# A change to a kernel

A Trainium2 kernel in raw Bass. Each change is traced through the code before it is run; then its result is given, and at the end why.

## The inputs

From the reference program:

~~~python
D_MODEL = 2048
BATCH = 1
SEQ = 512
DEPTH = 1
DEC_BATCH = 1
DEC_SEQ = 64
PAST_LEN = 512
CHUNK = 64
HEAD_DIM = 128
D_A = D_MODEL // 2
N_BLOCKS_A = D_A // HEAD_DIM
H_B = D_MODEL // 4 // HEAD_DIM
H_C = D_MODEL // 4 // HEAD_DIM
D_B = H_B * HEAD_DIM
D_C = H_C * HEAD_DIM
D_MIX = D_A + D_B + D_C
CONV_W = 4
LRU_C = 8.0
N_PREV_CHUNKS = 8
BAND = N_PREV_CHUNKS * CHUNK
REL_CLIP = 256
N_REL = 2 * REL_CLIP + 1
D_FF = 4 * D_MODEL
D_IN = 2 * D_A + 3 * D_B + 3 * D_C + H_C
SPLITS = (D_A, 2 * D_A, 2 * D_A + D_B, 2 * D_A + 2 * D_B, 2 * D_A + 3 * D_B,
          2 * D_A + 3 * D_B + D_C, 2 * D_A + 3 * D_B + 2 * D_C, 2 * D_A + 3 * D_B + 3 * D_C)
ALPHA = (2 * DEPTH) ** 0.25
BETA = (8 * DEPTH) ** -0.25
Q_BLOCK = 128
SCALE = HEAD_DIM ** -0.5
LN_EPS = 1e-5
NEG = -1e30
kernel_name = "hybrid_streaming_encoder_step"
~~~

## The kernel

This version passes the check below. Parts that the changes do not touch are left out, as marked.

~~~python
import concourse.bass as bass
from concourse import mybir
from contextlib import ExitStack
F32, F32R = mybir.dt.float32, mybir.dt.float32r
ALU, ACT, AX = mybir.AluOpType, mybir.ActivationFunctionType, mybir.AxisListType
D, SEQ, DEC, PAST, HD, DA, DFF = 2048, 512, 64, 512, 128, 1024, 8192
TOK, HALF = SEQ + DEC, (SEQ + DEC) // 2
KT = D // 128
NA = DA // 128
NH = 4
CONV = 4
NREL, CLIP = 513, 256
# ... lines 13 to 17 left out
UK, UC = 8, 256
N_IB, N_I = 10, 20
IN_A = ((0, 0), (0, 1), (1, 0), (1, 1)) + tuple((j, g) for g in range(2, 8) for j in range(2)) + ((0, 8), (0, 9), (1, 8), (1, 9))
I_SNAP, I_C00, I_SIG, I_POST, I_COMBO, I_F = N_IB, N_IB, 3 * N_IB, 5 * N_IB, 4, 5
# ... lines 22 to 28 left out
N_SUPER, N_BLOCK = 3, 4
U_SUPER = 7 * N_BLOCK
N_O2, N_1A, N_1B, N_S = 2 * G_O2, 2 * G_1A, 2 * G_1B, 2 * G_S
N_F = N_S + N_SUPER * U_SUPER
N_E = N_F + 5 + 4 * N_BLOCK
# ... lines 34 to 39 left out
LOADS_F = LOADS_S + 3 * N_SUPER
POSTS_F = 6 * (N_ALL - N_BLOCK) + 6
C_O1 = 0
C_O2 = C_O1 + 8
SHIFT = (8, -8)
P_BANK = (6, 7, 4, 5, 6)
# ... lines 46 to 53 stand in the diff
CW = 580
S_AT = SEQ + CONV - 1
S_LEN = [128, 256, 384, SEQ, PAST + DEC]
S_OFF = [0, 128, 384, 768, 1280]
S_ALL = sum(S_LEN)
BW = 640
REV = BW - 1 - CLIP
# ... lines 61 to 68 stand in the diff
            return ctx.enter_context(nc.sbuf_tensor(name, shape, dt))
        def sem(name):
            return ctx.enter_context(nc.semaphore(name))
        class Region:
            def __init__(self):
                self.stack = ExitStack()
            def sb(self, name, shape, dt=F32):
                return self.stack.enter_context(nc.sbuf_tensor(name, shape, dt))
# ... lines 77 to 81 left out
        ident = sb("ident", [128, 128])
        ones = sb("ones", [128, 128])
# ... lines 84 to 87 left out
        last = sb("last", [128, 64])
        sb("behind_last", [64, 128])
        eps = sb("eps", [128, 1])
# ... lines 91 to 95 left out
        RST = sb("row_rstd", [128, 6])
# ... lines 97 to 102 left out
        M = r.sb("band_bias", [128, NH, BW])
        r.close()
        r = Region()
        BF = r.sb("fox_bias", [128, S_ALL])
# ... lines 107 to 112 left out
        CQ = [r.sb(f"c_tile{q}", [128, 2, HALF]) for q in range(2)]
# ... lines 114 to 116 left out
        ST = r.sb("row_stats", [128, 6, 8, 6])
# ... lines 118 to 120 left out
        A10_0, A11_0, A10_1F, SIG2F = (r.sb(n, [128, UK, UC]) for n in ("a10_even", "a11_even", "a10_odd_last", "sigma_last"))
        r.close()
        r = Region()
        E4 = r.sb("x1_e4", [128, KT, TOK], F32R)
# ... lines 125 to 131 stand in the diff
        r.close()
        R = sb("resid", [128, KT, TOK])
        r = Region()
        YH = r.sb("y_hi", [128, KT, TOK], F32R)
# ... lines 136 to 144 left out
        HE6, HB01, HE1 = (r.sb(f"h_{n}", [128, UK, HALF]) for n in ("e6", "b01", "e1"))
        r.close()
        r = Region()
        GR, BR, GQ = r.sb("ln2_g_rows", [128, D]), r.sb("ln2_b_rows", [128, D]), r.sb("ln2_g_quarters", [128, QC4])
# ... lines 149 to 167 left out
        YL = r.sb("y_lo", [128, KT, TOK], F32R)
# ... lines 169 to 172 left out
        r.close()
        r = Region()
        r.sb("x1_e7_hi_too", [128, UK * HALF])
# ... lines 176 to 182 stand in the diff
        r.close()
        r = Region()
        r.sb("h_e7_hi", [128, UK, HALF])
# ... lines 186 to 189 left out
        RAWX = [r.sb(f"raw_extra{s}", [128, UK, UC]) for s in range(2)]
# ... lines 191 to 231 left out
        Y1 = r.sb("y_1", [128, KT, HALF])
        r.close()
        sb("region_h", [128, KT * TOK])
        SSA = sb("ss_a", [128, TOK])
        FRAW = sb("w_forget", [128, KT, NH])
        LZ = sb("lz", [128, 4, NA])
        SUM8 = sb("sum_parts", [2 * NH + 1, NH])
# ... lines 239 to 245 stand in the diff
        A00, S10, S11 = RAW[0], [A10_0, A10_1], [A11_0, RAW[1]]
        HE4, HB10_E = R[:, UK:KT, 0:HALF], R[:, UK:KT, HALF:TOK]
        X1 = dict(b00=R[:, 0:UK, 0:HALF], b01=R[:, 0:UK, HALF:TOK], b10=R[:, UK:KT, 0:HALF], b11=R[:, UK:KT, HALF:TOK])
        HSD = nc.dram_tensor("h_scratch", [N_SB, 128, UK, HALF], F32).ap()
        VS = nc.dram_tensor("v_scratch", [N_ALL, 128, 2, HALF], F32).ap()
        YD = nc.dram_tensor("down_scratch", [2, 128, KT, HALF], F32).ap()
# ... lines 252 to 259 left out
        unit_done = sem("unit_done")
# ... lines 261 to 264 left out
        wf_in, wf_zero, wf_hi, wf_lo = sem("w_forget_in"), sem("w_forget_tail"), sem("w_forget_hi"), sem("w_forget_lo")
# ... lines 266 to 275 left out
        a_done, ti_done, th_done, gi_done = sem("a_done"), sem("ti_done"), sem("th_done"), sem("gi_done")
        xc_done, gp_done, gg_done = sem("first_tap_done"), sem("gelu_poly_done"), sem("gelu_gg_done")
        m2_done, sq_done = sem("m2_done"), sem("sq_done")
        y_done, ss_done = sem("y_done"), sem("ss_done")
# ... lines 280 to 285 left out
        ysq, yss, y_mm, y_sd, y_g = (sem(n) for n in ("ysq", "yss", "y_mm", "y_sd", "y_g"))
# ... lines 287 to 291 left out
        ln_sum, ln_mean, ln_xc, ln_sq, ln_ss, ln_var, ln_sd, ln_rs, ln_scaled, x1_done = (
            sem(f"ln1_{n}") for n in ("sum", "mean", "centred", "squared", "sumsq", "variance", "sd", "rstd", "scaled", "done"))
        xs_out, combo = sem("x1_out"), sem("x1_combination")
        f_hi, f_lo = sem("x1_hi"), sem("x1_lo")
# ... lines 296 to 303 left out
        y0_in = [sem(f"down_rest_in{b}") for b in range(4)]
        part_in = [sem(f"part_in{p}") for p in range(4)]
        vd_out, cd_out = ([sem(f"down_{n}{q}") for q in range(2)] for n in ("v_out", "c_out"))
        d_m0, d_ev = sem("down_first_tile"), [sem(f"down_added{m}") for m in range(2)]
        gb_in, rows_t, rows_c = sem("gain_shift_in"), sem("rows_t"), sem("rows_c")
        stats_done, row_sd, row_rs = sem("stats_done"), sem("row_sd"), sem("row_rstd")
        row_g, row_y, rs_diag = (sem(n) for n in ("row_gain", "row_y", "rstd_diagonal"))
# ... lines 311 to 319 stand in the diff
                self.eng, self.s, self.n, self.base, self.stack = eng, s, 0, 0, []
            def __call__(self, ins):
                ins.then_inc(self.s, 1)
                self.n += 1
                self.eng.wait_ge(self.s, self.base + self.n)
            def enter(self, i, per, times):
                self.stack.append((self.n, self.base, per, times))
# ... lines 327 to 455 left out
        def block_f(b):
            return N_SB + N_BLOCK * N_SUPER + b, N_F + 5 + 4 * b, POSTS_F + 5 * b
        def raw_e(v):
            return RAW[v % 2], raw_in[v % 2], 16 * (LOADS_F + 2 + v // 2 + 1)
        def tile_e(v):
            return 4 * P_E[v][1] + 2 * P_E[v][0]
# ... lines 462 to 468 stand in the diff
            return vd_out[b % 2], 16 * (5 * su + 3 + b // 2)
        def c_free(i, su, b):
            return cd_out[i], 16 * (7 * su + 3 + b)
        block = ctx.enter_context(nc.Block())
        @block.sync
        def _(sp):
# ... lines 475 to 496 left out
            sp.wait_ge(combo, 4)
            sp.wait_ge(f_lo, 4)
# ... lines 499 to 784 left out
            sp.dma_start(HB10_F[:, :, :], h_factor(1, 0, su)).then_inc(part_in[3], 16)
            sp.wait_ge(unit_done, n + 2 + 3)
            sp.wait_ge(lo_done, N_E + 3)
            weights_e(2)
            load_y0(1)
            for v in range(3, 7):
                sp.wait_ge(lo_done, N_E + v - 2 + 3)
# ... lines 792 to 810 stand in the diff
        def _(act):
            chain = Chain(act, act_c)
            load_piece(act, 0, 0)
            def hi_in(u, src):
                act.wait_ge(unit_done, u + 1)
                act.activation(WH[u % 2][:, :, :], src[:, :, :], ACT.Copy).then_inc(hi_done, 1)
# ... lines 817 to 819 left out
            def factor_hi_in(F, src, n):
                act.wait_ge(combo, n)
                act.activation(F[0][:, :, :], src, ACT.Copy).then_inc(f_hi, 1)
            def snapshot_in(a):
# ... lines 824 to 829 left out
                act.activation(VV[q][:, :, :], PS[:, b:b + 2, 0:HALF], ACT.Copy).then_inc(snap, 1)
                act.wait_ge(snap, g + 1)
                act.dma_start(VIN[g], VV[q][:, :, :]).then_inc(va_out[q], 16)
            def store_c00(g):
                act.wait_ge(c00_add, g + 1)
                act.dma_start(in_rows(0, g, 0), CQ[g % 2][:, :, :]).then_inc(ca_out[g % 2], 16)
# ... lines 836 to 845 left out
            for a in range(4, N_I):
# ... lines 847 to 856 left out
                if a == 5:
                    act.wait_ge(vec_t, 1)
                    act.activation(VT1[:, :], PS[:, 6, 0:96], ACT.Copy).then_inc(vec_done, 1)
# ... lines 860 to 1068 left out
            def deviation_c(h):
                act.wait_ge(y_mm, 2 + h)
                act.activation(QR[:, HALF * h:HALF * h + HALF], PS[:, 6 + h, 0:HALF], ACT.Sqrt, bias=eps[:, :],
                               scale=1.0 / (NH * HD)).then_inc(y_sd, 1)
# ... lines 1073 to 1087 left out
            def squares(p, h):
# ... lines 1089 to 1100 left out
            def hi_1a(a):
                buf, landed, count = raw_1a(a)
# ... lines 1103 to 1194 left out
            def hi_a(su, a):
                buf, landed, count = raw_a(su, a)
# ... lines 1197 to 1244 left out
            def first_products(su):
                A = phase_a(su)
                g, _ = sb_down(su, 0)
                for a in range(8):
# ... lines 1249 to 1261 left out
                    act.activation(tile[:, :, :], PS[:, b:b + 2, 0:HALF], ACT.Copy).then_inc(snap, 1)
                    for n, (F, raw) in enumerate(((F7, HE7[:, :, :]), (F6, HE6[:, :, :]), (F5, HE1[:, :, :]), (F4, HE4))):
                        if a == n:
                            act.wait_ge(combo, I_COMBO + 4 * su + 5 + n)
# ... lines 1266 to 1273 left out
            for a in range(5):
# ... lines 1275 to 1283 left out
                act.activation(tile[:, :, :], PS[:, b:b + 2, 0:HALF], ACT.Copy).then_inc(snap, 1)
                if a < 3:
                    act.wait_ge(combo, I_COMBO + 4 * su + 5 + a)
                    factor_hi((F7, F6, F5)[a], (HE7, HE6, HE1)[a][:, :, :])
            def hi_e(v):
                buf, landed, count = raw_e(v)
                act.wait_ge(landed, count)
                act.wait_ge(unit_done, N_E + v + 1)
                act.activation(WH[(v + 1) % 2][:, :, :], buf[:, :, :], ACT.Copy).then_inc(hi_done, 1)
            for b in range(N_BLOCK):
# ... lines 1294 to 1300 left out
                else:
                    hi_e(0)
                    hi_e(1)
                    act.wait_ge(combo, I_COMBO + 4 * su + 8)
                    factor_hi(F4F, HE1[:, :, :])
            def rows_copy(s):
# ... lines 1307 to 1316 stand in the diff
            def row_centred(h, t, n):
                act.wait_ge(row_rs, n)
                r = row_tile(h, t)
# ... lines 1320 to 1350 stand in the diff
            for s, n in ((lo_done, 2), (hi_done, 1), (unit_done, 2), (ev[0], 1), (ev[1], 1), (pv_done, 2), (yv, 1), (bf_done, 1),
                         (va_out[0], 16), (va_out[1], 16), (ca_out[0], 16), (ca_out[1], 16), (c_out[0], 16), (c_out[1], 16),
                         (v_out[1], 16), (d_ev[0], 1), (d_ev[1], 1), (raw_in[0], 32), (raw_in[1], 32)):
                dve.sem_inc(s, n)
            chain(dve.memset(eps[:, :], EPS))
            def lo_in(u, src):
                dve.wait_ge(hi_done, u + 2)
                dve.tensor_tensor(WL[u % 2][:, :, :], src[:, :, :], WH[u % 2][:, :, :].bitcast(F32), ALU.subtract).then_inc(lo_done, 1)
            def first_quarter_in(a):
# ... lines 1360 to 1364 left out
                dve.tensor_tensor(CQ[q][:, :, :], PS[:, b:b + 2, 0:HALF], VV[q][:, :, :], ALU.add).then_inc(c00_add, 1)
            def factor_lo_in(F, src, n):
                dve.wait_ge(f_hi, n)
                dve.tensor_tensor(F[1][:, :, :], src, F[0][:, :, :].bitcast(F32), ALU.subtract).then_inc(f_lo, 1)
            def combine_in(out, a, b, n, minus=False):
                if minus:
                    dve.scalar_tensor_tensor(out, a, -1.0, b, ALU.mult, ALU.subtract).then_inc(combo, 1)
                else:
                    dve.tensor_tensor(out, a, b, ALU.subtract).then_inc(combo, 1)
                dve.wait_ge(combo, n)
# ... lines 1375 to 1579 left out
            def head(hc):
                q, h, par = hc // NH, hc % NH, hc % 2
                def score(i):
                    n = DEC if i == 4 else 128
                    dve.wait_ge(sc, hc * 5 + (i + 1))
                    if q:
                        dve.wait_ge(bf_done, 5 * h + i + 2)
                        bias = BF[0:n, S_OFF[i]:S_OFF[i] + S_LEN[i]]
                    else:
                        at = 0 if i == 4 else 512 - 128 * i
                        bias = one(M, h)[0:n, at:at + S_LEN[i]]
# ... lines 1591 to 1676 left out
            def add_out(v, m):
                h, u = divmod(v, 8)
                dve.wait_ge(*((unit_done, N_O2 + v + 3) if m else (o_m0, v + 1)))
                at = R[:, 2 * u + m, HALF * h:HALF * h + HALF]
# ... lines 1681 to 1683 left out
            def wide(ap):
                return ap.unsqueeze(1).to_broadcast([128, 4, HALF])
# ... lines 1686 to 1843 left out
            def factor_rest(F, raw, n):
                dve.wait_ge(f_hi, I_F + n)
                dve.tensor_tensor(F[1][:, :, :], raw[:, :, :], F[0][:, :, :].bitcast(F32), ALU.subtract).then_inc(f_lo, 1)
# ... lines 1847 to 1987 left out
            def lo_e(v):
                buf, _, _ = raw_e(v)
                dve.wait_ge(hi_done, N_E + v + 2)
                dve.tensor_tensor(WL[(v + 1) % 2][:, :, :], buf[:, :, :], WH[(v + 1) % 2][:, :, :].bitcast(F32), ALU.subtract).then_inc(lo_done, 1)
            for b in range(N_BLOCK):
# ... lines 1993 to 2006 left out
                dve.tensor_tensor(CQ[0][:, :, :], PS[:, 2:4, 0:HALF], VV[q][:, :, :], ALU.add).then_inc(post, 1)
# ... lines 2008 to 2016 left out
                dve.scalar_tensor_tensor(CQ[1][:, :, :], PS[:, 4:6, 0:HALF], -1.0, CQ[0][:, :, :], ALU.mult, ALU.subtract).then_inc(post, 1)
                dve.scalar_tensor_tensor(VV[q][:, :, :], PS[:, 4:6, 0:HALF], -1.0, VV[q][:, :, :], ALU.mult, ALU.subtract).then_inc(post, 1)
# ... lines 2019 to 2021 left out
                else:
                    dve.wait_ge(part_in[0], 16 * (su + 3))
                    dve.wait_ge(post, I_POST + p + 3)
                    dve.tensor_tensor(Y1[:, 14:16, :], Y1[:, 14:16, :], CQ[1][:, :, :], ALU.add).then_inc(y1_added, 1)
                    lo_e(0)
                dve.wait_ge(unit_done, n + 3 + 3)
                dve.tensor_tensor(CQ[0][:, :, :], PS[:, 6:8, 0:HALF], CQ[0][:, :, :], ALU.add).then_inc(post, 1)
                if not final:
                    lo_1b(n + 5, 0, S10F[q])
                else:
                    dve.wait_ge(post, I_POST + p + 5)
                    dve.tensor_tensor(Y1[:, 12:14, :], Y1[:, 12:14, :], CQ[0][:, :, :], ALU.add).then_inc(y1_added, 1)
# ... lines 2034 to 2040 stand in the diff
                for t in range(2):
                    st = dve.bn_stats(out=ST[:, 3 * h + t, u, :], in_=row_tile(h, t)[:, UC * u:UC * u + UC])
# ... lines 2043 to 2049 stand in the diff
                chain(mv)
                chain(dve.bn_aggr(out=MV[0:32, 3 * h + 2, :], in_=ST[0:32, 3 * h + 2, :, :]))
                for q in range(1, 4):
                    dve.tensor_copy(MV[32 * q:32 * q + 32, 3 * h + 2, :], MV[0:32, 3 * h + 2, :])
                for t in range(2):
                    mv = dve.bn_aggr(out=MV[:, 3 * h + t, :], in_=ST[:, 3 * h + t, :, :])
                mv.then_inc(stats_done, 1)
                dve.wait_ge(stats_done, STATS + n)
            def gain(h, t, c):
                r = row_tile(h, t)[:, c]
                dve.scalar_tensor_tensor(r, r, MV[:, 3 * h + t, 0:1], (GQ if t == 2 else GR)[:, c], ALU.subtract, ALU.mult).then_inc(row_g, 1)
            def shift(n, h, t, c):
                r = row_tile(h, t)[:, c]
                dve.wait_ge(row_g, n)
                dve.scalar_tensor_tensor(r, r, RST[:, 3 * h + t:3 * h + t + 1], (BQ if t == 2 else BR)[:, c], ALU.mult, ALU.add).then_inc(row_y, 1)
            def row_rstd(n, h):
                dve.wait_ge(row_sd, ROW_SD + n)
                dve.reciprocal(RST[:, 3 * h:3 * h + 3], RST[:, 3 * h:3 * h + 3]).then_inc(row_rs, 1)
# ... lines 2068 to 2118 stand in the diff
            chain(pool.memset(ident[:, :], 0.0))
            pool.affine_select(out=ident[:, :], in_=ident[:, :], compare_op=ALU.not_equal, fill=1.0, base=0,
                               pattern=[[-1, 128]], channel_multiplier=1).then_inc(const_done, 1)
            pool.memset(ones[:, :], 1.0).then_inc(const_done, 1)
            pool.memset(FW[:, 2 * NH * KT:].bitcast(F32), 0.0).then_inc(wf_zero, 1)
# ... lines 2124 to 2136 left out
            for dst, at, src in rows:
                v = src.rearrange("a (t p) -> (a t) p", p=128)
                pool.dma_start(dst[at:at + v.shape[0], :], v).then_inc(vec_in, 16)
            pool.dma_start(LF[:, 4:8, :], fox_logf.rearrange("(j p) h -> p j h", p=128)).then_inc(vec_in, 16)
            pool.dma_start(SUM8[2 * NH:2 * NH + 1, :], b_forget).then_inc(vec_in, 16)
# ... lines 2142 to 2159 left out
            def gelu_arg(i):
                pool.wait_ge(gp_done, i + 1)
                settle(pool)
                pool.tensor_tensor(AA[:, 0:TOK], AA[:, 0:TOK], GT[:, :], ALU.mult).then_inc(gi_done, 1)
# ... lines 2164 to 2195 left out
            for h in range(NH):
                pool.wait_ge(fb_in, 16 * (h + 1))
                for i in range(5):
                    n = DEC if i == 4 else 128
                    src = flat(FB)[0:n, SEQ:SEQ + PAST + DEC] if i == 4 else flat(FB)[:, 0:S_LEN[i]]
                    at = BF[0:n, S_OFF[i]:S_OFF[i] + S_LEN[i]]
# ... lines 2202 to 2207 left out
            for k in range(KT):
                pool.wait_ge(o_ev[k % 2], k // 2 + 1)
                if k == 0:
                    pool.tensor_copy(NS[:, :], R[:, 0, 0:HALF]).then_inc(ln_sum, 1)
                else:
                    pool.tensor_tensor(NS[:, :], NS[:, :], R[:, k, 0:HALF], ALU.add).then_inc(ln_sum, 1)
                pool.wait_ge(ln_sum, k + 1)
            pool.wait_ge(snap, I_SNAP + 4)
            for h in range(2):
                c = slice(HALF * h, HALF * h + HALF)
                for p in range(4):
                    pool.wait_ge(x1_done, KT * h + 4 * p + 4)
# ... lines 2220 to 2227 left out
            for su in range(N_SUPER):
# ... lines 2229 to 2240 left out
                for b in range(N_BLOCK):
                    g, _ = sb_down(su, b)
                    for count, i, l, tile, out in ((9, 1, 1, CQ[1], cd_out[1]), (11, 0, 1, CQ[0], cd_out[0]), (12, 1, 0, VV[b % 2], vd_out[b % 2])):
                        pool.wait_ge(post, I_POST + 6 * g + count)
                        add_rows(b, i, l, tile, out)
            for a, (j, b) in enumerate(P_F):
                pool.wait_ge(snap, I_SNAP + 2 * N_SB + 8 * N_SUPER + a + 1)
# ... lines 2248 to 2250 left out
                else:
                    pool.wait_ge(*((cd_out[0], 16 * (7 * N_SUPER + 2)) if b else (vd_out[0], 16 * (5 * N_SUPER + 2))))
                add_rows(b, 0, 0, tile, out)
            for b in range(N_BLOCK):
                _, _, p = block_f(b)
                for count, i, l, tile, out in ((3, 1, 1, CQ[1], cd_out[1]), (4, 1, 0, VV[b % 2], vd_out[b % 2]), (5, 0, 1, CQ[0], cd_out[0])):
                    if b < N_BLOCK - 1 or l == 0:
# ... lines 2258 to 2279 stand in the diff
            for _ in range(12):
                pe.transpose(PS[:, 3, 0:128], ident[:, :], ident[:, :])
            def block_product(s, m, k, F, bank, first, final, again=False):
                a, b = WH[s][:, k, 128 * m:128 * m + 128], WL[s][:, k, 128 * m:128 * m + 128]
                for n, (w, x) in enumerate(((a, F[0]), (a, F[1]), (b, F[0]))):
# ... lines 2285 to 2291 left out
            def z_products(n):
# ... lines 2293 to 2295 left out
                else:
                    pe.wait_ge(f_lo, 3)
                for p in range(2):
                    for k in range(KT):
                        F = ((F1, F2), (F7, F3))[n][k // UK]
# ... lines 2301 to 2477 left out
            def lower(v, m, ks):
# ... lines 2479 to 2596 left out
            def first_products(su):
                for a, (j, b) in enumerate(P_A):
                    pe.wait_ge(lo_done, su * U_SUPER + (N_S + a + 3))
                    if a < 2:
                        pe.wait_ge(f_lo, I_F + su * 7 + (8 + a))
# ... lines 2602 to 2612 left out
            for a, (j, b) in enumerate(P_F):
                pe.wait_ge(lo_done, N_F + a + 3)
                if a < 2:
                    pe.wait_ge(f_lo, I_F + su * 7 + 9)
# ... lines 2617 to 2622 left out
            for b in range(N_BLOCK):
                g, n, p = block_f(b)
                for j, (F, bank, before) in enumerate(((F6, 0, 1), (F5, 2, 2), (F7, 4, 4), (F3, 6, 5))):
                    pe.wait_ge(lo_done, n + j + 3)
                    if b == 0:
                        pe.wait_ge(f_lo, I_F + su * 7 + (11, 12, 13, 13)[j])
# ... lines 2629 to 2637 left out
            def rows_transposed(s):
                h, u = STEPS[s]
                b = 4 + 2 * (s % 2)
                if s < 2:
                    for i in range(3):
                        pe.wait_ge(part_in[i], 16 * (su + (4, 3, 3)[i]))
# ... lines 2644 to 2660 stand in the diff
                pe.wait_ge(lo_done, N_E + v + 3)
                if v == 3:
                    pe.wait_ge(f_lo, I_F + su * 7 + 14)
                for m in range(2):
                    if v < 2:
                        pe.wait_ge(post, I_POST + p + (2 if m else 1))
                    else:
# ... lines 2668 to 2699 stand in the diff
    import concourse.bacc as _bacc
    from concourse.bass_utils import run_bass_kernel_spmd as _run
    nc = _bacc.Bacc("TRN2", target_bir_lowering=False, num_devices=1)
    tokens = _np.concatenate([inputs["x_prompt"].reshape(SEQ, D), inputs["x_sample"].reshape(DEC, D)])
    laid_out = {"x": tokens.reshape(TOK, KT, 128).transpose(2, 1, 0)}
# ... lines 2705 to 2710 stand in the diff
        rows, columns = w.shape[-2] // (128 * UK), w.shape[-1] // UC
        laid_out[name] = w.reshape(rows, UK, 128, columns, UC).transpose(0, 3, 2, 1, 4)
    arrays, args = {}, []
    for name in _INS:
        a = _np.ascontiguousarray(laid_out[name] if name in laid_out else inputs[name]).reshape(_IN_SHAPES[name])
        arrays[f"in_{name}"] = a
        args.append(nc.dram_tensor(f"in_{name}", a.shape, F32, kind="ExternalInput").ap())
    for name, shape in _OUT_SHAPES.items():
# ... lines 2719 to 2721 left out
    rows = out["out_projected"].reshape(2 * NA + 6 * NH, 128, TOK).transpose(2, 0, 1)
    lru = out["out_lru"].reshape(128, 2, NA).transpose(1, 2, 0)
    def part(r, t, n):
# ... lines 2725 to 2730 stand in the diff
~~~

## The check

Each version is built for the chip and then run in the instruction-level simulator with its race detector on. The run must end, and the outputs must be finite and agree with the reference within bounds. A version can fail by a data race, a semaphore race, a deadlock, NaN or inf, wrong values, a read of memory that it has not written, or a refusal by the build. The simulator fills memory that was never written with NaN and refuses most reads of bytes that still belong to an earlier tile. The race detector takes semaphore waits and drains, with what follows from them, as order. Queue order serves between TensorE's matmuls and transposes, except in the row-tile case below; on another engine it does not order a compute instruction's write after an earlier compute instruction's read, whatever the distance. It also counts as data races, when nothing orders them, two engines on one PSUM bank and 32-partition quadrant, reads included; two matmuls from different row tiles of one tiling mode into one bank and quadrant; and two Pool instructions in which different Q7 cores both read or both write the same 16 partitions, the cores being counted from each operand's start partition. A wait on an engine's compute instruction covers its earlier compute instructions. Most reads of SBUF or PSUM bytes last written under another tensor's name are refused, padding included.

## Change 1, to the kernel above

~~~diff
--- before.py
+++ after.py
@@ -46,8 +46,11 @@
 BLK = UK * HALF
 ROW_T = ((0, 128), (128, 128), (256, 32))
 QC4 = D // 4
-STEPS = [(1, u) for u in range(8)] + [(0, u) for u in (2, 4, 6, 0, 1, 3, 5, 7)]
-AFTER = (((0,), (1,)), ((2,), (3, 4)), ((5,), (6,)), ((7,), (8,)), ((9,), (10,)), ((11,), (12,)), ((13,), (14,)))
+STEPS = [(1, u) for u in range(8)]
+AFTER = (((0, 1), (2, 3)), ((4, 5), (6, 7)))
+EARLY = ((4, 6), (8, 10))
+OUT_ORDER = (0, 2, 12, 4, 6, 14, 8, 10)
+N_EARLY = 4 * 128
 P_F = ((0, 0), (0, 1), (0, 2), (0, 3), (1, 0))
 P_E = ((0, 1), (0, 2), (0, 3), (1, 0), (1, 1), (1, 2), (1, 3))
 XW = 584
@@ -61,8 +64,8 @@
 EW = 768
 def encoder_step(nc, x, state_conv, state_lru, band_k, band_v, fox_k, fox_v, fox_logf,
                  w_in, w_f, w_conv, b_conv, w_ra, b_ra, w_rx, b_rx, lam, rel_bias, b_forget, g_mix, w_out,
-                 ln1_g, ln1_b, w_up, w_down, ln2_g, ln2_b,
-                 y_prompt, y_sample, IN, lru, p_fl, s_fl):
+                 ln1_g, ln1_b, w_up, w_down, ln2_g, ln2_b, ln2_columns,
+                 y_first, y_rest, IN, lru, p_fl, s_fl):
     ctx = ExitStack()
     with ctx:
         def sb(name, shape, dt=F32):
@@ -125,7 +128,8 @@
         r.close()
         r = Region()
         ROWS_1 = r.sb("y_rows_1", [128, 2, D])
-        ROWQ = [r.sb(f"y_rows_rest_{h}", [128, QC4]) for h in range(2)]
+        ROWQ = r.sb("y_rows_rest", [128, QC4])
+        r.sb("y_rows_gap_too", [128, QC4])
         BQ = r.sb("ln2_b_quarters", [128, QC4])
         r.sb("y_rows_gap", [128, QC4])
         HB10_F = r.sb("h_b10_last", [128, UK, HALF])
@@ -176,7 +180,7 @@
         X1A = [r.sb(f"x1_alpha{n}", [128, 4, HALF]) for n in range(2)]
         r.close()
         r = Region()
-        Y0, ROWS_0 = r.sb("y_0", [128, KT, HALF]), r.sb("y_rows_0", [128, 2, D])
+        Y0, SQ0 = r.sb("y_0", [128, KT, HALF]), r.sb("y_0_squared", [128, KT, HALF])
         r.close()
         r = Region()
         F7, F3 = ([r.sb(f"x1_{n}_{p}", [128, UK, HALF], F32R) for p in ("hi", "lo")] for n in ("e7", "b11"))
@@ -239,7 +243,10 @@
         gelu0, half = sb("gelu_0", [128, 1]), sb("half", [128, 1])
         PS = ctx.enter_context(nc.psum_tensor("psum", [128, 8, 512], F32))
         PSF = PS[:, :, :].rearrange("p b c -> p (b c)")
-        DIAG = [HB10_F[:, k, 0:128] for k in range(2)]
+        DIAG = HB10_F[:, 1, 0:128]
+        SD0, RS0, DSQ, VAR0, NDELTA = (HB10_F[:, k, :] for k in range(2, 7))
+        SUM0, DSUM = CQ
+        G2, B2 = last[:, 16:32], last[:, 32:48]
         F4 = [E4[:, UK:KT, HALF:TOK], E4[:, UK:KT, 0:HALF]]
         QB, QC, QT, QR = YF[:, KT - 1, :], QF[0], KF[0], VF[0]
         S10F, F4F = [A10_0, A10_1F], F5
@@ -311,9 +318,13 @@
         out_rows, out_rows_p = sem("out_rows"), sem("out_rows_first")
         x1_in, ya_out, ysq_a, ya_in, s4_in = y0_in, row_sd, rs_diag, (y1_added, stats_done), xs_out
         row_z = snap
+        l2_sum, l2_mm, l2_d, l2_sq, l2_fold, l2_var, l2_sd, l2_rs, l2_z = ln_sum, ln_mean, ln_xc, ln_sq, ln_ss, ln_var, ln_sd, ln_rs, ln_scaled
+        SUM_2, MM_2, D_2, SQ_2, FOLD_2, VAR_2, SD_2, RS_2, Z_2 = 18, 2, 8, 4, 6, 2, 2, 2, 8
+        l2_part, l2_n, l2_c, l2_cp, l2_zp, l2_out = gi_done, ysq, yss, ss_done, wf_zero, sq_done
+        PART_2, N_2, C_2, CP_2, ZP_2, OUT_2 = 8, 9, 5, 8, 3, 8
         piece_in = [stores, out_rows] + [sem(f"w_piece_in{p}") for p in (2, 3)]
         piece_mm = sem("w_piece_multiplied")
-        Y0_IN, STORED, GB_IN, DIAG_AT, ROW_SD, STATS = 16 + 16, 32, 160, 1 + NA, 16 * NA, 16
+        Y0_IN, STORED, GB_IN, DIAG_AT, ROW_SD, STATS = 16 + 16, 32, 16 * 11, 1 + NA, 16 * NA, 16
         ROW_Z = I_SNAP + 2 * N_SB + 8 * N_SUPER + len(P_F)
         class Chain:
             def __init__(self, eng, s):
@@ -462,7 +473,7 @@
         def tile_f(a):
             return tile_a(N_SUPER, a, 0) if a < 4 else (CQ[a % 2], cd_out[a % 2], 16 * (7 * N_SUPER + 2))
         def row_tile(h, t):
-            return ROWQ[h][:, :] if t == 2 else (ROWS_0, ROWS_1)[h][:, t, :]
+            return ROWQ[:, :] if t == 2 else ROWS_1[:, t, :]
         def rest_at(u):
             return slice(32 * (u // 2), 32 * (u // 2) + 32), slice(UC * (u % 2), UC * (u % 2) + UC)
         def v_free(su, b):
@@ -792,19 +803,23 @@
                 weights_e(v)
                 if v < 6:
                     load_y0((v - 1) % 4)
+                if v == 4:
+                    sp.wait_ge(combo, I_COMBO + 4 * su + 8)
+                    sp.dma_start(GR[:, :], ln2_g.to_broadcast([128, D])).then_inc(gb_in, 16)
+                    sp.dma_start(BR[:, :], ln2_b.to_broadcast([128, D])).then_inc(gb_in, 16)
+                    for q in range(4):
+                        p, c = slice(32 * q, 32 * q + 32), slice(QC4 * q, QC4 * q + QC4)
+                        sp.dma_start(GQ[p, :], ln2_g[:, c].to_broadcast([32, QC4])).then_inc(gb_in, 16)
+                        sp.dma_start(BQ[p, :], ln2_b[:, c].to_broadcast([32, QC4])).then_inc(gb_in, 16)
+                    sp.dma_start(last[:, 16:48], ln2_columns.rearrange("p n k -> p (n k)")).then_inc(gb_in, 16)
             sp.wait_ge(row_y, 1)
-            sp.dma_start(y_prompt[288:416, :], ROWS_1[:, 0, :]).then_inc(out_rows, 16)
-            sp.wait_ge(rows_c, 16 + 4)
-            sp.dma_start(y_prompt[416:512, :], ROWS_1[0:96, 1, :]).then_inc(out_rows, 16)
-            sp.dma_start(y_sample[0:32, :], ROWS_1[96:128, 1, :]).then_inc(out_rows, 16)
-            sp.wait_ge(row_y, 2)
-            for q in range(4):
-                sp.dma_start(y_prompt[256:288, QC4 * q:QC4 * q + QC4], ROWQ[0][32 * q:32 * q + 32, :]).then_inc(out_rows, 16)
-            for c in range(2):
-                at = slice(D // 2 * c, D // 2 * c + D // 2)
-                sp.wait_ge(row_y, 2 + c + 1)
-                sp.dma_start(y_prompt[0:128, at], ROWS_0[:, 0, at]).then_inc(out_rows, 16)
-            sp.wait_ge(out_rows, 16 * 13 + STORED)
+            sp.dma_start(y_rest[0:128, :], ROWS_1[:, 0, :]).then_inc(out_rows, 16)
+            sp.wait_ge(rows_c, 8 + 4)
+            sp.dma_start(y_rest[128:256, :], ROWS_1[:, 1, :]).then_inc(out_rows, 16)
+            for n, k in enumerate(OUT_ORDER):
+                sp.wait_ge(l2_out, OUT_2 + 2 * n + 2)
+                sp.dma_start(y_first[:, k:k + 2, :], Y0[:, k:k + 2, :]).then_inc(out_rows, 16)
+            sp.wait_ge(out_rows, 16 * 10 + STORED)
             sp.wait_ge(out_rows_p, 16 * 4)
             sp.wait_ge(stores, 16 * 3 + STORED)
         @block.scalar
@@ -1307,10 +1322,9 @@
                 h, u = STEPS[s]
                 c, b = slice(UC * u, UC * u + UC), 4 + 2 * (s % 2)
                 act.wait_ge(rows_t, s + 1)
-                big = (ROWS_0, ROWS_1)[h][:, 0:2, c]
-                act.activation(big, PS[:, b, :].rearrange("p (t c) -> p t c", t=2), ACT.Copy)
+                act.activation(ROWS_1[:, 0:2, c], PS[:, b, :].rearrange("p (t c) -> p t c", t=2), ACT.Copy)
                 p, c = rest_at(u)
-                act.activation(ROWQ[h][p, c], PS[0:32, b + 1, 0:UC], ACT.Copy).then_inc(rows_c, 1)
+                act.activation(ROWQ[p, c], PS[0:32, b + 1, 0:UC], ACT.Copy).then_inc(rows_c, 1)
             def row_sds(n, h):
                 act.wait_ge(stats_done, STATS + n)
                 act.activation(RST[:, 3 * h:3 * h + 3], MV[:, 3 * h:3 * h + 3, 1], ACT.Sqrt, bias=eps[:, :]).then_inc(row_sd, 1)
@@ -1320,31 +1334,50 @@
                 act.activation(r, r, ACT.Identity, bias=NM[:, 3 * h + t:3 * h + t + 1], scale=RST[:, 3 * h + t:3 * h + t + 1]).then_inc(row_z, 1)
             def rstd_diagonal(h, n):
                 act.wait_ge(row_rs, n)
-                act.activation(DIAG[h], ident[:, :], ACT.Identity, scale=RST[:, 3 * h + 1:3 * h + 2]).then_inc(rs_diag, 1)
-            def tile_copy(n, h, c):
-                act.wait_ge(rows_t, 16 + n + 1)
-                act.activation((ROWS_0, ROWS_1)[h][:, 1, 512 * c:512 * c + 512], PS[:, 4 * (1 - h) + c, :], ACT.Copy).then_inc(rows_c, 1)
+                act.activation(DIAG, ident[:, :], ACT.Identity, scale=RST[:, 3 * h + 1:3 * h + 2]).then_inc(rs_diag, 1)
+            def tile_copy(c):
+                act.wait_ge(rows_t, 8 + c + 1)
+                act.activation(ROWS_1[:, 1, 512 * c:512 * c + 512], PS[:, c, :], ACT.Copy).then_inc(rows_c, 1)
+            def y0_square(k, n, *ready):
+                for s, count in ready:
+                    act.wait_ge(s, count)
+                act.activation(SQ0[:, k:k + n, :], Y0[:, k:k + n, :], ACT.Square).then_inc(l2_sq, 1)
             for v in range(7):
-                if v == 5:
+                if v == 4:
                     rstd_diagonal(1, 2)
                     row_centred(1, 2, 2)
-                for s in AFTER[v][0]:
+                for s in AFTER[v][0] if v < 2 else ():
                     rows_copy(s)
                 if v < 5:
                     hi_e(v + 2)
-                for s in AFTER[v][1]:
+                for s in AFTER[v][1] if v < 2 else ():
                     rows_copy(s)
-                if v == 4:
+                if v == 2:
+                    y0_square(4, 2, (l2_d, D_2 + 1))
+                elif v == 3:
                     row_sds(1, 1)
-            rows_copy(15)
-            row_sds(2, 0)
+                    y0_square(8, 2, (l2_d, D_2 + 2))
+                    y0_square(12, 2, (l2_d, D_2 + 3))
+                elif v == 4:
+                    y0_square(0, 4, (l2_d, D_2 + 4))
+                    y0_square(6, 2, (d_ev[0], 1 + 5), (d_ev[1], 1 + 5))
+                elif v == 5:
+                    y0_square(10, 2, (d_ev[0], 1 + 6), (d_ev[1], 1 + 6))
+                elif v == 6:
+                    y0_square(14, 1, (d_ev[0], 1 + 7))
+                    y0_square(15, 1, (d_ev[1], 1 + 7))
+            act.wait_ge(l2_mm, MM_2 + 2)
+            act.activation(NDELTA, PS[:, 5, 0:HALF], ACT.Copy, scale=-1.0 / D).then_inc(l2_n, 1)
+            act.wait_ge(l2_n, N_2 + 1)
+            act.activation(DSQ, NDELTA, ACT.Square).then_inc(l2_n, 1)
+            act.wait_ge(l2_var, VAR_2 + 1)
+            act.activation(SD0, VAR0, ACT.Sqrt, bias=eps[:, :]).then_inc(l2_sd, 1)
             for c in range(4):
-                tile_copy(c, 1, c)
-            rstd_diagonal(0, 3)
-            for c in range(4):
-                tile_copy(4 + c, 0, c)
-                act.wait_ge(rows_c, 20 + c + 1)
-                act.dma_start(y_prompt[128:256, 512 * c:512 * c + 512], ROWS_0[:, 1, 512 * c:512 * c + 512]).then_inc(out_rows, 16)
+                tile_copy(c)
+            for k in OUT_ORDER:
+                act.wait_ge(*((l2_zp, ZP_2 + 1 + (k - 12) // 2) if k >= 12 else (l2_z, Z_2 + 1 + k // 4)))
+                for t in range(k, k + 2):
+                    act.activation(Y0[:, t, :], Y0[:, t, :], ACT.Identity, bias=B2[:, t:t + 1], scale=G2[:, t:t + 1]).then_inc(l2_out, 1)
         @block.vector
         def _(dve):
             chain = Chain(dve, dve_c)
@@ -2034,7 +2067,6 @@
                     dve.wait_ge(part_in[3], 16 * (2 * su + 3))
                     combine(HE1[:, :, :], HE1[:, :, :], HB10_F[:, :, :], 4 * su + 8, minus=True)
                     lo_e(1)
-                    factor_rest(F4F, HE1, 7 * su + 14)
             def row_stats(s):
                 h, u = STEPS[s]
                 dve.wait_ge(rows_c, s + 1)
@@ -2043,7 +2075,7 @@
                 chain(st)
             def rest_stats(h, n, s):
                 dve.wait_ge(rows_c, s + 1)
-                chain(dve.bn_stats(out=ST[:, 3 * h + 2, n, :], in_=ROWQ[h][:, UC * n:UC * n + UC]))
+                chain(dve.bn_stats(out=ST[:, 3 * h + 2, n, :], in_=ROWQ[:, UC * n:UC * n + UC]))
             def row_means(n, h):
                 for q in range(1, 4):
                     mv = dve.tensor_copy(ST[0:32, 3 * h + 2, 2 * q:2 * q + 2, :], ST[32 * q:32 * q + 32, 3 * h + 2, 0:2, :])
@@ -2068,51 +2100,87 @@
                 dve.wait_ge(row_rs, 2 * n - 1)
                 if h:
                     dve.scalar_tensor_tensor(NM[:, 3:6], MV[:, 3:6, 0], -1.0, RST[:, 3:6], ALU.mult, ALU.mult).then_inc(row_rs, 1)
-            def add_y0(v):
+            def add_y0(v, m):
                 i, b = P_E[v]
+                dve.wait_ge(*((unit_done, N_E + v + 3) if m else (d_m0, v + 1)))
+                dve.wait_ge(y0_in[b], Y0_IN)
+                if v >= 4:
+                    dve.wait_ge(l2_d, D_2 + v - 3)
+                at = Y0[:, tile_e(v) + m, :]
+                dve.tensor_tensor(at, at, PS[:, 2 * m + v % 2, 0:HALF], ALU.subtract if i else ALU.add).then_inc(d_ev[m], 1)
+            def y0_shifted(n, b):
+                dve.wait_ge(l2_mm, MM_2 + 1)
+                dve.wait_ge(y0_in[b], Y0_IN)
                 for m in range(2):
-                    dve.wait_ge(*((unit_done, N_E + v + 3) if m else (d_m0, v + 1)))
-                    dve.wait_ge(y0_in[b], Y0_IN)
-                    at = Y0[:, tile_e(v) + m, :]
-                    dve.tensor_tensor(at, at, PS[:, 2 * m + v % 2, 0:HALF], ALU.subtract if i else ALU.add).then_inc(d_ev[m], 1)
-            for v in range(4):
-                add_y0(v)
-                lo_e(v + 2)
-                for s in ((0,), (1, 2), (3, 4, 5), (6, 7))[v]:
-                    row_stats(s)
+                    dve.wait_ge(d_ev[m], 1 + (b if b else 4))
+                t = Y0[:, 4 * b:4 * b + 4, :]
+                dve.scalar_tensor_tensor(t, wide(PS[:, 4, 0:HALF]), -1.0 / N_EARLY, t, ALU.mult, ALU.add).then_inc(l2_d, 1)
+                dve.wait_ge(l2_d, D_2 + n)
+            def y0_centred(k, n, count):
+                t = Y0[:, k:k + n, :]
+                dve.tensor_tensor(t, t, NDELTA.unsqueeze(1).to_broadcast([128, n, HALF]), ALU.add).then_inc(l2_c, 1)
+            def y0_scaled(k, centred, n):
+                t = Y0[:, k:k + 4, :]
+                dve.wait_ge(l2_c, C_2 + centred)
+                dve.tensor_tensor(t, t, wide(RS0), ALU.mult).then_inc(l2_z, 1)
+            add_y0(0, 0)
+            add_y0(0, 1)
+            lo_e(2)
+            for s in range(4):
+                row_stats(s)
+            add_y0(1, 0)
+            add_y0(1, 1)
+            lo_e(3)
+            for s in range(4, 8):
+                row_stats(s)
             for n in range(2):
                 rest_stats(1, n, 6 + n)
+            add_y0(2, 0)
+            add_y0(2, 1)
+            y0_shifted(1, 1)
+            lo_e(4)
             row_means(1, 1)
-            add_y0(4)
+            add_y0(3, 0)
+            y0_shifted(2, 2)
+            add_y0(3, 1)
+            lo_e(5)
+            y0_shifted(3, 3)
+            row_rstd(1, 1)
+            add_y0(4, 0)
+            y0_shifted(4, 0)
+            add_y0(4, 1)
             lo_e(6)
-            row_stats(8)
-            row_rstd(1, 1)
             dve.wait_ge(gb_in, GB_IN)
             gain(1, 0, slice(0, D))
-            add_y0(5)
-            row_stats(9)
-            row_stats(10)
+            add_y0(5, 0)
             shift(1, 1, 0, slice(0, D))
-            row_stats(11)
-            row_stats(12)
-            rest_stats(0, 0, 11)
-            row_stats(13)
-            add_y0(6)
+            add_y0(5, 1)
             gain(1, 1, slice(0, D))
-            row_stats(14)
-            row_stats(15)
-            rest_stats(0, 1, 15)
-            row_means(2, 0)
-            lower, upper = slice(0, D // 2), slice(D // 2, D)
-            gain(0, 1, lower)
-            row_rstd(2, 0)
-            gain(0, 1, upper)
-            gain(0, 2, slice(0, QC4))
-            gain(0, 0, lower)
-            gain(0, 0, upper)
-            shift(5, 0, 2, slice(0, QC4))
-            shift(6, 0, 0, lower)
-            shift(7, 0, 0, upper)
+            add_y0(6, 0)
+            dve.wait_ge(l2_part, PART_2 + 1)
+            chain(dve.tensor_tensor(DSUM[:, 0, :], DSUM[:, 0, :], DSUM[:, 1, :], ALU.add))
+            dve.wait_ge(d_ev[0], 1 + 7)
+            dve.tensor_tensor(DSUM[:, 0, :], DSUM[:, 0, :], Y0[:, 14, :], ALU.add).then_inc(l2_fold, 1)
+            dve.wait_ge(l2_part, PART_2 + 2)
+            chain(dve.tensor_tensor(SQ0[:, 4, :], SQ0[:, 4, :], SQ0[:, 5, :], ALU.add))
+            dve.wait_ge(l2_sq, SQ_2 + 7)
+            dve.tensor_tensor(SQ0[:, 4, :], SQ0[:, 4, :], SQ0[:, 14, :], ALU.add).then_inc(l2_fold, 1)
+            add_y0(6, 1)
+            dve.wait_ge(l2_n, N_2 + 1)
+            y0_centred(0, 4, 1)
+            dve.wait_ge(l2_n, N_2 + 2)
+            dve.wait_ge(l2_mm, MM_2 + 3)
+            dve.scalar_tensor_tensor(VAR0, PS[:, 6, 0:HALF], 1.0 / D, DSQ, ALU.mult, ALU.subtract).then_inc(l2_var, 1)
+            y0_centred(4, 1, 2)
+            dve.wait_ge(l2_sd, SD_2 + 1)
+            dve.reciprocal(RS0, SD0).then_inc(l2_rs, 1)
+            dve.wait_ge(l2_rs, RS_2 + 1)
+            y0_scaled(0, 1, 1)
+            y0_centred(5, 3, 3)
+            y0_scaled(4, 3, 2)
+            y0_centred(10, 2, 4)
+            dve.wait_ge(l2_cp, CP_2 + 3)
+            y0_scaled(8, 4, 3)
         @block.gpsimd
         def _(pool):
             chain = Chain(pool, pool_c)
@@ -2258,22 +2326,51 @@
                         pool.wait_ge(post, I_POST + p + count)
                         add_rows(b, i, l, tile, out)
             pool.wait_ge(combo, I_COMBO + 4 * N_SUPER + 8)
-            pool.wait_ge(unit_done, N_E + 2 + 3)
-            pool.dma_start(GR[:, :], ln2_g.to_broadcast([128, D])).then_inc(gb_in, 16)
-            pool.dma_start(BR[:, :], ln2_b.to_broadcast([128, D])).then_inc(gb_in, 16)
+            pool.wait_ge(f_hi, I_F + 7 * N_SUPER + 14)
+            pool.tensor_tensor(F4F[1][:, :, :], HE1[:, :, :], F4F[0][:, :, :].bitcast(F32), ALU.subtract).then_inc(f_lo, 1)
+            def arrived(v):
+                for m in range(2):
+                    pool.wait_ge(d_ev[m], 1 + v + 1)
+            def added(out, a, b):
+                return pool.tensor_tensor(out, a, b, ALU.add)
+            def y0(k):
+                return Y0[:, k:k + 2, :]
+            squares = SQ0[:, 4:6, :]
+            total = DSUM[:, :, :]
+            arrived(1)
+            chain(added(SUM0[:, :, :], *(Y0[:, a:b, :] for a, b in EARLY)))
+            added(SUM0[:, 0, :], SUM0[:, 0, :], SUM0[:, 1, :]).then_inc(l2_sum, 1)
+            pool.wait_ge(l2_sq, SQ_2 + 2)
+            chain(added(squares, squares, SQ0[:, 8:10, :]))
+            pool.wait_ge(l2_sq, SQ_2 + 3)
+            chain(added(squares, squares, SQ0[:, 12:14, :]))
+            pool.wait_ge(l2_d, D_2 + 4)
+            chain(added(total, y0(12), y0(0)))
+            chain(added(total, total, y0(2)))
+            pool.wait_ge(l2_sq, SQ_2 + 4)
+            chain(added(squares, squares, SQ0[:, 0:2, :]))
+            chain(added(squares, squares, SQ0[:, 2:4, :]))
+            arrived(4)
+            chain(added(total, total, y0(6)))
+            pool.wait_ge(l2_sq, SQ_2 + 5)
+            chain(added(squares, squares, SQ0[:, 6:8, :]))
+            pool.wait_ge(gb_in, GB_IN)
+            pool.wait_ge(row_z, ROW_Z + 1)
+            chain(pool.tensor_tensor(ROWQ[:, :], ROWQ[:, :], GQ[:, :], ALU.mult))
+            arrived(5)
+            added(total, total, y0(10)).then_inc(l2_part, 1)
+            pool.wait_ge(l2_sq, SQ_2 + 6)
+            added(squares, squares, SQ0[:, 10:12, :]).then_inc(l2_part, 1)
+            chain(pool.tensor_tensor(ROWQ[:, :], ROWQ[:, :], BQ[:, :], ALU.add))
             for q in range(4):
-                p, c = slice(32 * q, 32 * q + 32), slice(QC4 * q, QC4 * q + QC4)
-                pool.dma_start(GQ[p, :], ln2_g[:, c].to_broadcast([32, QC4])).then_inc(gb_in, 16)
-                pool.dma_start(BQ[p, :], ln2_b[:, c].to_broadcast([32, QC4])).then_inc(gb_in, 16)
-            def gain_and_shift(h, n):
-                r = ROWQ[h][:, :]
-                pool.wait_ge(row_z, ROW_Z + n)
-                chain(pool.tensor_tensor(r, r, GQ[:, :], ALU.mult))
-                chain(pool.tensor_tensor(r, r, BQ[:, :], ALU.add))
-            pool.wait_ge(gb_in, GB_IN)
-            gain_and_shift(1, 1)
-            for q in range(4):
-                pool.dma_start(y_sample[32:64, QC4 * q:QC4 * q + QC4], ROWQ[1][32 * q:32 * q + 32, :]).then_inc(out_rows_p, 16)
+                pool.dma_start(y_rest[256:288, QC4 * q:QC4 * q + QC4], ROWQ[32 * q:32 * q + 32, :]).then_inc(out_rows_p, 16)
+            pool.wait_ge(l2_n, N_2 + 1)
+            for n, k in enumerate((12, 14, 8)):
+                pool.tensor_tensor(y0(k), y0(k), NDELTA.unsqueeze(1).to_broadcast([128, 2, HALF]), ALU.add).then_inc(l2_cp, 1)
+            pool.wait_ge(l2_rs, RS_2 + 1)
+            for n, k in enumerate((12, 14)):
+                pool.wait_ge(l2_cp, CP_2 + n + 1)
+                pool.tensor_tensor(y0(k), y0(k), RS0.unsqueeze(1).to_broadcast([128, 2, HALF]), ALU.mult).then_inc(l2_zp, 1)
         @block.tensor
         def _(pe):
             pe.wait_ge(const_done, 3)
@@ -2644,17 +2741,12 @@
                     pe.wait_ge(post, I_POST + POSTS_F + 5 * (N_BLOCK - 1) + 4 + s)
                 else:
                     pe.wait_ge(rows_c, s - 1)
-                if s == 11:
-                    pe.wait_ge(y0_in[0], Y0_IN)
-                elif h == 0:
-                    for m in range(2):
-                        pe.wait_ge(d_ev[m], s - (8 if s < 11 else 9) + 2)
-                elif u >= 6:
+                if u >= 6:
                     pe.wait_ge(y1_added, 16 + 2)
                 for n, (t0, w) in enumerate(ROW_T):
                     for m in range(2):
                         at = 256 * (n % 2) + 128 * m
-                        tt = pe.transpose(PS[0:w, b + n // 2, at:at + 128], (Y0, Y1)[h][:, 2 * u + m, t0:t0 + w], ident[:, :])
+                        tt = pe.transpose(PS[0:w, b + n // 2, at:at + 128], Y1[:, 2 * u + m, t0:t0 + w], ident[:, :])
                 tt.then_inc(rows_t, 1)
             _, _, p = block_f(N_BLOCK - 1)
             for v, (i, _) in enumerate(P_E):
@@ -2668,32 +2760,39 @@
                         pe.wait_ge(d_ev[m], v)
                     mm = half_products((v + 1) % 2, m, F4F if i else F2, 2 * m + v % 2)
                     mm.then_inc(unit_done if m else d_m0, 1)
-                    for s in AFTER[v][m]:
+                    for s in AFTER[v][m] if v < 2 else ():
                         rows_transposed(s)
-            rows_transposed(15)
-            for m in range(2):
-                pe.wait_ge(d_ev[m], len(P_E) + 1)
+                    if (v, m) == (2, 0):
+                        pe.wait_ge(rows_c, 7)
+                        pe.wait_ge(l2_sum, SUM_2 + 1)
+                        pe.matmul(PS[:, 4, 0:HALF], ones[:, :], SUM0[:, 0, :], start=True, stop=True).then_inc(l2_mm, 1)
+            pe.wait_ge(l2_fold, FOLD_2 + 1)
+            pe.matmul(PS[:, 5, 0:HALF], ones[:, :], DSUM[:, 0, :], start=True, stop=False)
+            pe.wait_ge(d_ev[1], 1 + len(P_E))
+            pe.matmul(PS[:, 5, 0:HALF], ones[:, :], Y0[:, 15, :], start=False, stop=True).then_inc(l2_mm, 1)
+            pe.wait_ge(rows_c, 8)
+            pe.wait_ge(l2_fold, FOLD_2 + 2)
+            pe.matmul(PS[:, 6, 0:HALF], ones[:, :], SQ0[:, 4, :], start=True, stop=False)
+            pe.wait_ge(l2_sq, SQ_2 + 8)
+            pe.matmul(PS[:, 6, 0:HALF], ones[:, :], SQ0[:, 15, :], start=False, stop=True).then_inc(l2_mm, 1)
             pe.wait_ge(gb_in, GB_IN)
-            for h in (1, 0):
-                if h == 0:
-                    pe.wait_ge(rows_c, 16)
-                for c in range(4):
-                    pe.matmul(PS[:, 4 * (1 - h) + c, :], ident[:, :], BR[:, 512 * c:512 * c + 512], start=True, stop=False)
-                pe.wait_ge(rs_diag, DIAG_AT + 1 - h)
-                for c in range(4):
-                    pe.wait_ge(row_g, 2 if h else 3 if c < 2 else 4)
-                    pe.matmul(PS[:, 4 * (1 - h) + c, :], DIAG[h], (ROWS_0, ROWS_1)[h][:, 1, 512 * c:512 * c + 512], start=False, stop=True).then_inc(rows_t, 1)
+            for c in range(4):
+                pe.matmul(PS[:, c, :], ident[:, :], BR[:, 512 * c:512 * c + 512], start=True, stop=False)
+            pe.wait_ge(rs_diag, DIAG_AT + 1)
+            pe.wait_ge(row_g, 2)
+            for c in range(4):
+                pe.matmul(PS[:, c, :], DIAG, ROWS_1[:, 1, 512 * c:512 * c + 512], start=False, stop=True).then_inc(rows_t, 1)
 _INS = ["x", "state_conv", "state_lru", "cache_band_k", "cache_band_v", "cache_fox_k", "cache_fox_v",
         "cache_fox_logf", "w_in", "w_forget", "w_conv", "b_conv", "w_rg_a", "b_rg_a", "w_rg_x", "b_rg_x", "lru_lambda", "rel_bias",
-        "b_forget", "g_mix", "w_out", "ln1_g", "ln1_b", "w_up", "w_down", "ln2_g", "ln2_b"]
+        "b_forget", "g_mix", "w_out", "ln1_g", "ln1_b", "w_up", "w_down", "ln2_g", "ln2_b", "ln2_columns"]
 _IN_SHAPES = {
     "x": (128, KT, TOK), "state_conv": (CONV - 1, DA), "state_lru": (1, DA),
     "cache_band_k": (NH, HD, PAST), "cache_band_v": (NH, 128, 4, HD), "cache_fox_k": (NH, HD, PAST),
     "cache_fox_v": (NH, 128, 4, HD), "cache_fox_logf": (PAST, NH), "w_in": (2, F_COL // UC, 128, UK, UC), "w_forget": (128, KT, NH), "w_conv": (CONV, DA),
     "b_conv": (1, DA), "w_rg_a": (NA, HD, HD), "b_rg_a": (1, DA), "w_rg_x": (NA, HD, HD), "b_rg_x": (1, DA),
     "lru_lambda": (1, DA), "rel_bias": (NH, NREL), "b_forget": (1, NH), "g_mix": (1, D), "w_out": (2, D // UC, 128, UK, UC),
-    "ln1_g": (1, D), "ln1_b": (1, D), "w_up": (2, DFF // UC, 128, UK, UC), "w_down": (8, D // UC, 128, UK, UC), "ln2_g": (1, D), "ln2_b": (1, D)}
-_OUT_SHAPES = {"y_prompt": (SEQ, D), "y_sample": (DEC, D), "projected": (2 * NA + 6 * NH, 128, TOK), "lru": (128, 2 * NA),
+    "ln1_g": (1, D), "ln1_b": (1, D), "w_up": (2, DFF // UC, 128, UK, UC), "w_down": (8, D // UC, 128, UK, UC), "ln2_g": (1, D), "ln2_b": (1, D), "ln2_columns": (128, 2, KT)}
+_OUT_SHAPES = {"y_first": (128, KT, HALF), "y_rest": (HALF, D), "projected": (2 * NA + 6 * NH, 128, TOK), "lru": (128, 2 * NA),
                "p_logf": (SEQ, NH), "s_logf": (DEC, NH)}
 def kernel(**inputs):
     import numpy as _np
@@ -2705,6 +2804,7 @@
     for name in ("band", "fox"):
         laid_out[f"cache_{name}_k"] = inputs[f"cache_{name}_k"].reshape(PAST, NH, HD).transpose(1, 2, 0)
         laid_out[f"cache_{name}_v"] = inputs[f"cache_{name}_v"].reshape(4, 128, NH, HD).transpose(2, 1, 0, 3)
+    laid_out["ln2_columns"] = _np.stack([inputs[f"ln2_{n}"].reshape(KT, 128).T for n in "gb"], axis=1)
     w_in = inputs["w_in"].reshape(D, D_IN)
     laid_out["w_forget"] = w_in[:, F_COL:].reshape(KT, 128, NH).transpose(1, 0, 2)
     for name, w in (("w_in", w_in[:, 0:F_COL]), ("w_out", inputs["w_out"]), ("w_up", inputs["w_up"]), ("w_down", inputs["w_down"])):
@@ -2725,6 +2825,7 @@
         conv = rows[t.stop - CONV + 1:t.stop, 0:NA].reshape(1, 1, CONV - 1, DA)
         heads = [rows[t, 2 * NA + NH * i:2 * NA + NH * i + NH].reshape(1, 1, n, NH, HD) for i in (1, 2, 4, 5)]
         return [conv, lru[r].reshape(1, 1, DA)] + heads + [out[("out_p_logf", "out_s_logf")[r]].reshape(1, 1, n, NH)]
-    returned = [out["out_y_prompt"].reshape(1, SEQ, D), out["out_y_sample"].reshape(1, DEC, D)]
+    y = _np.concatenate([out["out_y_first"].reshape(128, KT, HALF).transpose(2, 1, 0).reshape(HALF, D), out["out_y_rest"].reshape(HALF, D)])
+    returned = [y[0:SEQ].reshape(1, SEQ, D), y[SEQ:TOK].reshape(1, DEC, D)]
     returned += part(0, slice(0, SEQ), SEQ) + part(1, slice(SEQ, TOK), DEC)
     return tuple(_np.ascontiguousarray(a) for a in returned)
~~~

### Trace

**Step 1. Hunks in diff order.**
- Constants: `STEPS` drops to 8, `AFTER` to two entries; `EARLY`, `OUT_ORDER`, `N_EARLY=512` are new.
- Signature: adds `ln2_columns`, `y_first`, `y_rest`.
- Memory: `ROWQ` becomes one tensor plus a gap; `SQ0` replaces `ROWS_0`; `DIAG`, `SD0`..`NDELTA` sit in `HB10_F`; `SUM0, DSUM = CQ`; `G2`, `B2` in `last`.
- Semaphores: `l2_*` names alias old ones with bases; `GB_IN` is 176.
- SP: gain and shift loads move here at v==4; new stores.
- ACT: squares, `NDELTA`, `DSQ`, `SD0`, final affine.
- DVE: `factor_rest(F4F..)` removed; shifts, folds, centring, scaling added.
- Pool: takes the `F4F[1]` residue, the sums, `ROWQ`, and part of the centring and scaling.
- PE: 8 row steps, sums in banks 4, 5, 6, row tile in banks 0-3.
- Host: new input and output layouts.

**Step 2. Space and aliases.** `Y0`+`SQ0` is 18432+18432 = 36864 bytes, equal to `F7`+`F3` (four of 9216) in a neighbouring region, so that region's need is not visibly raised. In the ROWS region, `ROWQ` plus its gap equals the old two, so `BQ` and `HB10_F` stay put. `ROWQ` for h=1 moves from 18432 to 16384, written from s=0. If its region shares the base of `a10_even, a11_even, a10_odd_last`, both addresses fall in `a10_odd_last`, so the old guard serves. The exact layout is left out. `SQ0` is first written after `l2_d`, which follows DVE's `unit_done` waits and so all products of block F.

**Step 3. Loads of gain and shift.** The removed Pool wait was `unit_done, N_E + 2 + 3` (unit 2). SP now has `combo` plus, at v=4, `lo_done` N_E+5, which is `lo_e(2)`, hence only unit 0. Is an operand of units 1 and 2 under `GR`, `BR`, `GQ`? The regions shown just before hold `YH` and then `HE6, HB01, HE1`; 8192+8192+2048 = 18432 is exactly two of those, and `combo` 4*su+8 is the last read of the h factors by DVE. `HE1`, which Pool and ACT still read, would lie past byte 18432. The declaration of `F2` is left out, so this is no proof, but no printed line puts it there. `BQ` is inside the ROWS region, already overwritten from unit 0 on. Count: 2+8+1 = 11, times 16 is `GB_IN`.

**Step 4. The residue on Pool.** `pool.wait_ge(f_hi, I_F + 7 * N_SUPER + 14)` matches the removed DVE wait with su=3. Could its `f_lo` increment meet an earlier DVE count? Pool first waits `combo` +8, a DVE instruction after all earlier `factor_rest` calls, which that wait covers. PE needs `f_lo` +14 at v=3; Pool does this before `arrived(1)`. No cycle. Operand dtypes are those DVE used, and SBUF only.

**Step 5. Row steps.** v=0: PE does s=0,1 after m=0 and s=2,3 after m=1; s=2 waits `rows_c` 1, s=3 waits 2. ACT copies 0,1, then `hi_e(2)` (unit 0, incremented before s=2), then 2,3. v=1 is alike with 4-7; s=6,7 need `y1_added` 18, reached before `lo_e(1)`. `rest_stats` waits `rows_c` 7 and 8, covering the even and odd columns.

**Step 6. Early mean.** `tile_e`: v=0..6 gives 4, 8, 12, 2, 6, 10, 14. `arrived(1)` is `d_ev` 3, so tiles 4,5,8,9 are complete; Pool sums them and PE multiplies into bank 4 after `rows_c` 7 (s=6 held 4 and 5). DVE reaches `y0_shifted(1,1)` after `add_y0(2,1)`; PE holds at (2,0) until Pool, which needs only `add_y0(1,1)`. DVE's `add_y0(2,0)` needs `d_m0`, already posted; `add_y0(2,1)` then follows. No circle. Shifts of blocks 1,2,3,0 require `d_ev` 2,3,4,5: each early tile is added. Later adds to tiles 6,10,14 wait `D_2`+1,+2,+3. Y0 loads 1,2,3,0 come at v=2..5 on SP, gated at most by `lo_e(3)`, before `add_y0(3,0)` needs block 0.

**Step 7. Does the sum miss tiles?** `total` holds 12,13,0-3,6,7,10,11; DVE adds 14, PE adds 15. Tiles 4,5,8,9 are absent, but after subtracting their own mean over 512 elements they sum to zero. `NDELTA` = -sum/2048 is right. Squares: 4,5,8,9,12,13,0-3,6,7,10,11,14,15, all sixteen. Variance is sum/D minus delta squared.

**Step 8. Middle and last trips on ACT, DVE and Pool.** ACT v=3: `hi_e(5)`, `row_sds`, squares at `D_2`+2,+3. v=4: `row_rs` 2 comes from `row_rstd(1,1)` on DVE, whose predecessors are `lo_e(5)` (hi_e(5) done) and `y0_shifted(3,3)`. `lo_e(6)` follows `hi_e(6)`, which needs unit 4. Pool's square counts 2..6 match the ACT order. At v=6: `add_y0(6,0)`, `l2_part`+1 (after `d_ev` 7), fold 1, `l2_part`+2 (square 6), square 7 (`d_ev[0]` 8), fold 2, `add_y0(6,1)`. PE meets fold 1, then `d_ev[1]` 8, then fold 2. Everything terminates.

**Step 9. In-place hazards.** DVE's `y0_centred(0,4)` overwrites tiles ACT squared and Pool summed: `l2_sq`+7 and `l2_part`+2 cover both. Pool's centring of 12,14,8 waits `l2_n`+1; ACT's instruction there follows all squares, and `l2_mm`+2 covers PE's read of tile 15 and, through fold 1, DVE's read of 14. Pool's own earlier reads were chained. Scaling: `l2_c` 1,3,4 and `l2_cp` 3 match the call order. Chained Pool operands all start at partition 0, so each core keeps its partitions.

**Step 10. PSUM.** Banks 0-3 are overwritten after `d_ev[1]` 8, DVE's last add, which covers `d_ev[0]`. Bank 4 is read only by DVE, 5 by ACT, 6 by DVE after `l2_mm`+3; `rows_c` 8 frees 6. The Trainium skill's PSUM page forbids two engines in one bank and quadrant; the tile copies wait `rows_t` 9..12 while PE writes the next bank. `VAR0` takes one PSUM input, which that page allows.

**Step 11. Final affine and stores.** ACT never waits `gb_in` before `G2`/`B2`. DVE waited it before `gain`, Pool before `ROWQ`; `l2_z` and `l2_zp` carry it. `Z_2`+1..3 and `ZP_2`+1,2 match. Two increments per pair give `OUT_2 + 2n + 2`. `out_rows` is 2+8 = 10. Does tokens 0-287 come back in order? `transpose(2,1,0)` yields [t,k,p], and the rest has 128+128+32 rows.

**Step 12. Scratch.** `HB10_F` slices are written after ACT's `combo` wait; each is written before read under that name. `CQ` is free: DVE's b=3 reads precede `d_ev`. Bases such as `SUM_2=18`, `ZP_2=3` and other users of `last` are left out.

**Step 13. Weighing.** No fault is closed on printed lines. The riskiest new access is SP's earlier write of `GR`/`BR`/`GQ`, closed by `sp.wait_ge(combo, I_COMBO + 4 * su + 8)` as far as the layout shows; a data race there is the leading alternative, then a wrong base count. The forecast is a pass.

Verdict before the run: it passes the check (chance of passing: 73 in 100).

### Result

The version deadlocked.

~~~text
DeadlockException: Deadlock detected!
simulate(): machine quiescent with 17 timeline(s) still parked — deadlock:
  core 0 I-20394: parked on SemWait { wait: SyncWait { sync_type: semaphore, id: 249, ant_name: Some("rstd_diagonal"), wait_mode: sem_ge_imm, wait_value: Some(10), wait_reg: None }, receive_overhead_ns: 12 }
  core 0 I-20409: parked on SemWait { wait: SyncWait { sync_type: semaphore, id: 97, ant_name: Some("barrier_Pool_Activation_PE_DVE_SP_release"), wait_mode: sem_ge_imm, wait_value: Some(1), wait_reg: None }, receive_overhead_ns: 11 }
  core 0 I-20413: parked on SemWait { wait: SyncWait { sync_type: semaphore, id: 96, ant_name: Some("barrier_Pool_Activation_PE_DVE_SP_gather"), wait_mode: sem_ge_imm, wait_value: Some(4), wait_reg: None }, receive_overhead_ns: 8 }
  core 0 I-3217: parked on SemWait { wait: SyncWait { sync_type: semaphore, id: 242, ant_name: Some("rows_t"), wait_mode: sem_ge_imm, wait_value: Some(9), wait_reg: None }, receive_overhead_ns: 8 }
[cut]
~~~

## Trying a fix

I-20394 waits for `rstd_diagonal` to reach 10: PE's `pe.wait_ge(rs_diag, DIAG_AT + 1)`, with `DIAG_AT` = 1 + NA = 9. In the passing kernel the same wait was `DIAG_AT + 1 - h`: 9 for the first diagonal, h=1, and 10 for the second, h=0. The change removed `rstd_diagonal(0, 3)` but kept the second one's count. One diagonal now lifts the semaphore only from 8 to 9. I-3217, at `rows_t` 9, is ACT's `tile_copy(0)`: eight row steps have posted, and the ninth needs the PE matmul behind the wait. The two barrier lines belong to engines already at the end; the rest is cut. The wait must be `DIAG_AT`. Lowering the constant would serve equally, but the wait is the changed line. The printed `ROW_SD`, `STATS` and `ROW_Z` are true bases, with n added, and stay.

~~~diff
--- before.py
+++ after.py
@@ -2779,5 +2779,5 @@
             for c in range(4):
                 pe.matmul(PS[:, c, :], ident[:, :], BR[:, 512 * c:512 * c + 512], start=True, stop=False)
-            pe.wait_ge(rs_diag, DIAG_AT + 1)
+            pe.wait_ge(rs_diag, DIAG_AT)
             pe.wait_ge(row_g, 2)
             for c in range(4):
~~~

The single diagonal brings the count to exactly 9, so PE issues the four matmuls, `rows_t` reaches 12, and ACT's copies and SP's second row store can follow. The wait still orders the diagonal's write before its read. The remaining risk is the tail that this stop hid: ACT's affine and the `OUT_2`, `Z_2` and `ZP_2` bases, whose earlier increments are partly left out, and the final values. The printed counts there agree, so a pass is likely. Chance of passing: 86 in 100.

The patched version passed the check.

The pass, taken with the deadlock at 10, confirms that 9 is the count after the one diagonal, and that no second fault behind the stop fails the check; the patched version was not run on a chip. The patch cures the fault: PE still waits for the diagonal before it reads `DIAG`. It gives up no part of the change, and the printed code shows no other place to mend.

## Why change 1 failed

A wait for at least a count can end only if the increments still left reach it. Before the change, the loop `for h in (1, 0)` paired each threshold with its own `rstd_diagonal` call; with one pass left, the threshold of the other pass has no call behind it. On a chip, not run, the same wait could never be met; the Trainium skill's page on debugging hangs lists unsatisfiable semaphore waits as a cause of hangs.

The trace in hindsight. Step 8 closed with "Everything terminates" after following PE only as far as fold 2. Step 10 then took "the tile copies wait `rows_t` 9..12" as met, without asking what PE waits for before those increments. No step visited `pe.wait_ge(rs_diag, DIAG_AT + 1)`, and step 1 did not list that semaphore.

The printed code was enough. In the passing kernel the second diagonal came only after the h=1 tile copies, which needed the wait for `DIAG_AT` met, so one diagonal was enough for 9. There only the wait for `DIAG_AT + 1` ordered ACT's write of `DIAG[0]` before PE's read, so in a version that passes the race detector one diagonal could not reach 10. The earlier increments, under the name `ysq_a`, are left out, but the passing kernel fixes this count without them. Step 13's "No fault is closed on printed lines" falls with it. The race named there as the alternative concerns lines the patch leaves alone, and the patched version passes with them.

To carry over. When a change removes increments of a semaphore, as when a loop loses a pass, count the increments left and compare them with each wait on that semaphore that stays; check whether the base constant already includes the first one.
